# A change to a kernel

A Trainium2 kernel in Tile. Each change is traced through the code before it is run; then its result is given, and at the end why.

## The inputs

From the reference program:

~~~python
D_MODEL = 1024
BATCH = 1
SEQ = 256
DEPTH = 2
N_HEADS = 16
HEAD_DIM = D_MODEL // N_HEADS
CONV_WIDTH = 31
D_FF = ((8 * D_MODEL // 3) + 127) // 128 * 128
N_EXPERTS = 8
TOP_K = 2
Q_BLOCK = 128
EPS = 1e-6
N_A_LAYERS = (DEPTH + 1) // 2
N_B_LAYERS = DEPTH - N_A_LAYERS
N_DENSE = (DEPTH + 1) // 2
N_MOE = DEPTH // 2
FORGET_BIAS_MEAN = 2.0
N_MIXERS = 2
N_POOL_LAYERS = (DEPTH + 1) // 2
N_ATTN_LAYERS = DEPTH // 2
POOL_WINDOWS = (2, 4, 8, 16)
N_POOL_GROUPS = len(POOL_WINDOWS)
POOL_GC = D_MODEL // N_POOL_GROUPS
HEAD_DIM_2 = 64
N_HEADS_2 = D_MODEL // HEAD_DIM_2
N_KV_HEADS = 4
N_GROUPS = N_HEADS_2 // N_KV_HEADS
WINDOW = 128
BLOCK = 128
QKV_DIM = (N_HEADS_2 + 2 * N_KV_HEADS) * HEAD_DIM_2
D_FF_2 = 2816
CONV_W = 3
RMS_EPS = 1e-6
_drawn_inputs = setup_inputs
def setup_inputs(seed=0):
    out = dict(first_inputs(seed))
    for name, value in second_inputs(seed + 1).items():
        if name != "x":
            out[name + "_2"] = value
    return out
def setup_inputs(seed=0):
    import zlib
    import numpy as np
    out = dict(_drawn_inputs(seed))
    spreads = {}
    factors = {'pool_b_2': 2.817, 'attn_b_qkv_2': 4.136, 'ffn_conv_b_2': 3.291}
    for name, (base, spread) in spreads.items():
        noise = np.random.default_rng([zlib.crc32(name.encode()), seed]).standard_normal(out[name].shape)
        drawn = base * np.exp(spread * noise) if base else spread * noise
        out[name] = jnp.asarray(drawn.astype(out[name].dtype))
    for name, factor in factors.items():
        out[name] = (out[name] * factor).astype(out[name].dtype)
    return out
~~~

## The kernel

This version passes the check below. Parts that the changes do not touch are left out, as marked.

~~~python
import numpy as np
import concourse.bass as bass
import concourse.tile as tile
from concourse import mybir
F32 = mybir.dt.float32
F32R = mybir.dt.float32r
I32 = mybir.dt.int32
AF = mybir.ActivationFunctionType
ALU = mybir.AluOpType
AX = mybir.AxisListType
PSUM = bass.MemoryType.PSUM
P = 128
S = 256
D = 1024
NT = D // P
# ... lines 16 to 37 left out
CONST_C = [("bv", 256), ("dist", 384)]
# ... lines 39 to 44 left out
OFF_A, NA = offsets(CONST_A)
# ... lines 46 to 52 left out
def unit_plan():
# ... lines 54 to 59 left out
    def ffn(ph, gate, up, g0, u0, down):
        for p in range(NP_FF):
            u.append((ph, "col", gate, g0 + 256 * p))
            u.append((ph, "col", up, u0 + 256 * p))
            if p > 1:
                u.append((ph, "row", down, 256 * (p - 2)))
        for p in (NP_FF - 2, NP_FF - 1):
            u.append((ph, "row", down, 256 * p))
# ... lines 68 to 130 left out
def pack_weights(I):
# ... lines 132 to 145 left out
    for i, (_ph, kind, name, a) in enumerate(PLAN):
# ... lines 147 to 151 left out
        if kind == "both":
# ... lines 153 to 156 left out
            continue
# ... lines 158 to 160 left out
        elif kind == "colm":
            dst.reshape(P, 2, 8, P)[...] = w[:, a:a + 256].reshape(8, P, 2, P).transpose(1, 2, 0, 3)
        elif kind == "colq":
            n = 256 * a
            dst.reshape(P, 8, 256)[...] = w[:, cols[n:n + 256]].reshape(8, P, 256).transpose(1, 0, 2)
        elif kind == "half":
# ... lines 167 to 169 left out
        elif kind == "row":
            dst.reshape(P, 2, 1024)[...] = w[a:a + 256].reshape(2, P, 1024).transpose(1, 0, 2)
        elif kind == "rowq":
# ... lines 173 to 184 left out
def shape_constants():
    r = np.arange(P)
    out = {"ident": np.eye(P), "one": np.ones((P, P)),
# ... lines 188 to 198 left out
def pack_consts(I):
# ... lines 200 to 207 left out
    c.update({
        "gm0": vec(I["mix_norm"][0]), "gf0": vec(I["ffn_norm"][0]), "gkv": vec(I["kv_norm"]),
        "gm1": vec(I["mix_norm"][1]), "gf1": vec(I["ffn_norm"][1]), "gfin": vec(I["final_norm"]),
        "hm0": vec(I["norm_mix_2"][0]), "hf0": vec(I["norm_ffn_2"][0]),
# ... lines 212 to 220 left out
        "bf": np.concatenate([I["b_f"], np.zeros(P - 16, np.float32)])[:, None], "rb": rep(I["router_b"][0]),
# ... lines 222 to 227 left out
    a = np.concatenate([c[n] for n, _ in CONST_A], axis=1)
    b = np.concatenate([c[n] for n, _ in CONST_B], axis=1)
    late = np.concatenate([c[n] for n, _ in CONST_C] + [c["hrow"]], axis=1)
    return np.ascontiguousarray(a), np.ascontiguousarray(b), np.ascontiguousarray(late)
def pack(I):
    I = {k: np.asarray(v) for k, v in I.items()}
    ca, cb, cc = pack_consts(I)
    x = np.ascontiguousarray(I["x"][0].reshape(S, NT, P).transpose(2, 1, 0))
    return {"xt": x, "band": band_constants(), "ca": ca, "cb": cb, "cc": cc, "ws": pack_weights(I)}
class Stream:
    def __init__(self, nc, pools, ws, band, order, native):
# ... lines 239 to 241 left out
        self.nload = self.nh = self.nl = self.pos = 0
# ... lines 243 to 259 left out
    def load_halves(self, between):
        for i in range(2):
            self.raw[i] = self.rawp.tile([P, 2048], F32, name="raw")
        for m in range(2):
            for i in range(2):
                w = slice(1024 * m, 1024 * m + 1024)
# ... lines 266 to 269 left out
    def fill(self):
        while self.nload < len(self.order):
            if len(self.raw.keys() - self.beyond) < RAW_BUFS:
                self.load()
            elif self.spare:
# ... lines 275 to 282 left out
    def h(self, most=9):
        while most and self.nh < min(len(self.order), self.pos + HIGH_BUFS + self.over):
# ... lines 285 to 293 left out
    def l(self, most=9):
        while most and self.nl < min(self.nh, self.pos + LOW_BUFS + self.over):
            i = self.nl
            if i not in self.native:
                most -= 1
                raw = self.raw.pop(i)
                own = self.rooms.get(i)
                t = self.lo[i] = own() if own else self.lp.tile([P, 2048], F32R, name="wl")
                self.nc.vector.tensor_tensor(out=t, in0=raw, in1=self.hi[i].bitcast(F32), op=ALU.subtract)
                if self.lent and i in self.beyond:
                    self.spare.append(raw)
            self.nl += 1
        self.fill()
    def cur(self, ahead=0):
        i = self.pos + ahead
        return (self.raw[i], None) if i in self.native else (self.hi[i], self.lo[i])
    def adv(self):
        i = self.pos
        if i in self.native:
            self.raw.pop(i)
        else:
            self.hi.pop(i)
            self.lo.pop(i)
        self.pos += 1
        self.fill()
    def done(self):
        self.adv()
        self.h()
        self.l()
ALL = ("conv", "ffn", "att", "moe", "pool", "ffa", "at2", "ffb")
# ... lines 324 to 327 left out
class Builder:
    def __init__(self, tc, A, phases, ctx):
# ... lines 330 to 332 left out
        self.cp = ep(tc.tile_pool(name="consts", bufs=1))
# ... lines 334 to 337 left out
        self.wk = ep(tc.tile_pool(name="wk", bufs=2))
        self.sm = ep(tc.tile_pool(name="sm", bufs=3))
        self.dram = ep(tc.tile_pool(name="dram", bufs=1, space=bass.MemoryType.DRAM))
        self.ps = ep(tc.tile_pool(name="ps", bufs=4, space=PSUM))
        ep(tc.manual_schedule())
        self.x = self.cp.tile([P, NT, S], F32, name="x")
        self.ca = self.cp.tile([P, NA], F32, name="ca")
        self.cb = self.cp.tile([P, NB], F32, name="cb")
        nv = 8 * len(VECS)
        nc.sync.dma_start(out=self.ca[:, 0:nv], in_=A["ca"][:, 0:nv])
# ... lines 348 to 351 left out
        self.st = Stream(nc, (self.rawp, self.hp, self.lp), A["ws"], A["band"], order, native)
# ... lines 353 to 355 left out
        self.st.load_halves(lambda: nc.sync.dma_start(out=self.ca[:, nv:NA], in_=A["ca"][:, nv:NA]))
        self.st.fill()
        nc.sync.dma_start(out=self.cb, in_=A["cb"])
        self.ident = self.c("ident")
# ... lines 360 to 367 left out
    def c(self, name, i=0, n=None):
        if name in OFF_A:
            t, (o, w) = self.ca, OFF_A[name]
        elif name in OFF_C:
            t, (o, w) = self.cc, OFF_C[name]
        else:
            t, (o, w) = self.cb, OFF_B[name]
        if n is None:
            return t[:, o:o + w]
        return t[:, o + i:o + i + n]
    def big(self, dt, name):
        return self.b8.tile([P, 2048], dt, name=name, tag="b8")
    def bank(self, tag, dt=F32):
# ... lines 381 to 400 stand in the diff
        units = [self.st.cur(i) for i in range(len(acts))]
        for j in tiles:
            o = acc[j // 2][:, (j % 2) * S:(j % 2 + 1) * S]
            for i, (xh, xl) in enumerate(acts):
                H, L = units[i]
                for m in range(2):
                    w = slice(m * 1024 + j * P, m * 1024 + j * P + P)
                    a = slice(m * S, (m + 1) * S)
                    self.mm3(o, H[:, w], L[:, w], xh[:, a], xl[:, a],
                             first and i == 0 and m == 0 and j % 2 == 0, last and i == len(acts) - 1 and m == 1)
    def unit_down_rows(self, acc, acts, last, ts=range(2)):
        units = [self.st.cur(i) for i in range(len(acts))]
        for t in ts:
            for q in range(2):
                for i, (xh, xl) in enumerate(acts):
                    H, L = units[i]
                    for m in range(2):
                        a = slice(m * S + t * P, m * S + t * P + P)
                        w = slice(m * 1024 + q * 512, m * 1024 + q * 512 + 512)
                        self.mm3(acc[2 * t + q], xh[:, a], xl[:, a], H[:, w], L[:, w], False,
                                 last and i == len(acts) - 1 and m == 1)
    def rows_of_x(self, acc):
        for j in range(NT):
            for t in range(2):
                self.mm(acc[2 * t + j // 4][:, (j % 4) * P:(j % 4) * P + P], self.x[:, j, t * P:t * P + P],
                        self.ident, j % 4 == 0, False)
# ... lines 427 to 432 left out
    def rows(self, t, b):
# ... lines 434 to 442 left out
    def sums(self, total):
        ps = self.bank("g")
        for t in range(2):
            self.mm(ps[:, 2 * t:2 * t + 2], total[:, t * P:t * P + P], self.one[:, 0:2], True, True)
        return ps[:, 0:4:2]
    def plus(self, t, u):
        self.nc.vector.tensor_tensor(out=t, in0=t, in1=u, op=ALU.add)
        return t
    def fold(self, t):
        return self.plus(t[:, 0:S], t[:, S:2 * S])
# ... lines 453 to 456 left out
    def stats(self, total):
        return self.rstd(self.sums(total))
    def rsqrt(self, v, n=2):
# ... lines 460 to 464 left out
        for _ in range(3):
# ... lines 466 to 483 left out
    def bcast(self, r, name="rb", tag="g"):
        return self.bcast_out(self.bcast_mm(r, tag), name)
    def bcast_mm(self, r, tag):
        ps = self.bank(tag)
        for t in range(2):
            self.mm(ps[:, t * P:(t + 1) * P], r[:, t:t + 1].to_broadcast([P, P]), self.ident, True, True)
        return ps
    def bcast_out(self, ps, name="rb"):
        rb = self.wk.tile([P, S], F32, name=name, tag="rb")
        self.nc.scalar.activation(out=rb, in_=ps[:, :S], func=AF.Copy)
        return rb
    def rb2(self, rb):
        return rb[:, None, :].to_broadcast([P, 2, S])
    def v2(self, t):
        return t.rearrange("p (a s) -> p a s", a=2)
    def square(self, b):
        sq = self.wk.tile([P, 512], F32, name="sq", tag="w1", bufs=4)
        self.nc.scalar.activation(out=sq, in_=self.x2(b), func=AF.Square)
        return sq
    def gained_h(self, b, gain, xs):
        for j in (2 * b, 2 * b + 1):
            self.nc.scalar.activation(out=xs[0][:, j * S:(j + 1) * S], in_=self.x[:, j, :], func=AF.Copy,
                                      scale=self.c(gain, j, 1))
    def gained_l(self, b, gain, xs):
        for j in (2 * b, 2 * b + 1):
            w = slice(j * S, (j + 1) * S)
            self.nc.vector.scalar_tensor_tensor(xs[1][:, w], self.x[:, j, :], self.c(gain, j, 1),
                                                xs[0][:, w].bitcast(F32), op0=ALU.mult, op1=ALU.subtract)
    def added(self, acc, bias=None):
        def upd(b):
            if bias is None:
                self.nc.vector.tensor_tensor(out=self.x2(b), in0=self.x2(b), in1=acc[b], op=ALU.add)
                return
            for j in (2 * b, 2 * b + 1):
                self.nc.vector.scalar_tensor_tensor(
# ... lines 519 to 525 stand in the diff
            if upd is not None:
                upd(b)
            if xs:
# ... lines 529 to 539 stand in the diff
            self.st.l(1)
        return xs, total
    def conv(self):
        nc, st = self.nc, self.st
        W = TAPS - 1 + S
        xg = self.big(F32, "xg")
        self.table(AF.Sigmoid)
        sqs = []
        for b in range(4):
            sqs.append(self.square(b))
# ... lines 550 to 552 left out
            if b:
                self.plus(sqs[0], sqs[b])
        total = self.fold(sqs[0])
# ... lines 556 to 561 left out
        def product(ps, unit, m, x, ks=range(NT)):
            for k in ks:
                w = m * 1024 + k * P
                self.mm(ps[:, m * S:(m + 1) * S], unit[:, w:w + P], x[:, k * S:(k + 1) * S], k == 0, k == NT - 1)
        diags = []
        def diag(p, k0):
            dg = self.big(F32, "dg")
            n = min(8, PE_TAPS[p] - k0)
            def one(k):
                for m in range(2):
                    i = m * n + k
                    nc.scalar.activation(out=dg[:, i * P:(i + 1) * P], in_=self.ident, func=AF.Copy,
# ... lines 574 to 576 left out
        def taps_pe(p, dgs, up):
            ps = self.bank("g")
# ... lines 579 to 588 left out
        def glu(p, gps, aps, up, m):
            w = slice(m * S, (m + 1) * S)
            t = self.wk.tile([P, S], F32, name="gs")
            g, a = gps[:, w], aps[:, w]
            if p == 0:
                nc.vector.tensor_tensor(out=t, in0=g, in1=rb, op=ALU.mult)
                a = self.wk.tile([P, S], F32, name="us")
                nc.vector.tensor_tensor(out=a, in0=aps[:, w], in1=rb, op=ALU.mult)
# ... lines 597 to 600 left out
        def tap_act(p, up, i):
            k = PE_TAPS[p] + i
            d = self.rows(cc, p) if i == 0 else self.wk.tile([P, 512], F32, name="pr", tag=("sg", "us")[i % 2])
# ... lines 604 to 610 left out
            if i:
                nc.gpsimd.tensor_tensor(out=self.rows(cc, p), in0=self.rows(cc, p), in1=d, op=ALU.add)
# ... lines 613 to 622 left out
        def taps_add(p, *banks):
            for ps in banks:
                nc.vector.tensor_tensor(out=self.rows(cc, p), in0=self.rows(cc, p), in1=ps, op=ALU.add)
# ... lines 626 to 636 left out
        def centre(b):
            nc.vector.tensor_tensor(out=self.v2(self.rows(cc, b)), in0=self.v2(self.rows(cc, b)),
                                    in1=self.rb2(mub), op=ALU.subtract)
        def squares(b):
            sq[b] = self.wk.tile([P, 512], F32, name="csq", tag="y4", bufs=3)
            nc.scalar.activation(out=sq[b], in_=self.rows(cc, b), func=AF.Square)
        def steps(p, up, done=0):
# ... lines 644 to 651 left out
        ups, accs = [], []
        dgs = {2: [diag(2, 0)]}
        left = None
        for p in range(4):
            gps, aps = self.bank("g"), self.bank("g")
            ups.append(padded())
            accs.append([self.bank("acc") for _ in range(2)])
            up = ups[p]
            if p == 0:
                gate, lin = st.cur()[0], st.cur(1)[0]
                product(gps, gate, 0, xg, range(4))
                r = self.stats(total)
                product(gps, gate, 0, xg, range(4, NT))
                rb = self.bcast(r)
                product(aps, lin, 0, xg)
                glu(p, gps, aps, up, 0)
                for b in range(4):
                    nc.vector.tensor_tensor(out=self.v2(self.rows(xr, b)), in0=self.v2(self.rows(xg, b)),
                                            in1=self.rb2(rb), op=ALU.mult)
# ... lines 671 to 673 left out
                product(gps, gate, 1, xg)
                st.adv()
                product(aps, lin, 1, xg)
                st.adv()
                glu(p, gps, aps, up, 1)
                left = steps(p, up, early)
                continue
            for ps in (gps, aps):
                unit = st.cur()[0]
                for m in range(2):
                    product(ps, unit, m, xr)
                st.adv()
            for fs, n in zip(left, AHEAD[p - 1]):
                emit(fs, n)
            for m in range(2):
                glu(p, gps, aps, up, m)
            if p == 1:
                dgs[3] = [diag(3, k) for k in (0, 8)]
            if p == 3:
                left = [fs + gs for fs, gs in zip(left, steps(p, up))]
                continue
            for fs in left:
                emit(fs)
            left = steps(p, up)
# ... lines 698 to 701 left out
        mps = self.bank("g")
        for b in range(2):
            token_sums(mps, 0, self.rows(cc, b), b == 0, b == 1)
        mean = self.sm.tile([P, 2], F32, name="mu")
        nc.vector.tensor_scalar(mean, mps[:, 0:4:2], 2.0 / D, None, op0=ALU.mult)
        cps = taps_pe(2, dgs[2], ups[2])
        rps = self.bcast_mm(mean, "g")
        emit(left[0], 8)
        mub = self.bcast_out(rps, "mub")
        emit(left[0])
        lps = taps_pe(3, dgs[3], ups[3])
# ... lines 713 to 729 left out
        ss = self.bank("acc")
        token_sums(ss, 0, self.rows(cc, 2), True, False)
        token_sums(ss, 4, sq[0], False, False)
        for col, t in ((0, self.rows(cc, 3)), (4, sq[3])):
            half = self.wk.tile([P, S], F32, name="half", tag="rb")
# ... lines 735 to 747 left out
        rb = self.bcast_mm(r, "g")
# ... lines 749 to 752 left out
        def low(b):
            nc.vector.tensor_tensor(out=self.rows(sl, b), in0=self.rows(cc, b),
                                    in1=self.rows(sh, b).bitcast(F32), op=ALU.subtract)
        for b in range(4):
            w = self.v2(self.rows(cc, b))
            nc.vector.tensor_tensor(out=w, in0=w, in1=self.rb2(rb[:, 0:S]), op=ALU.mult)
# ... lines 759 to 763 left out
            nc.scalar.activation(out=self.rows(sh, b), in_=self.rows(cc, b), func=AF.Copy)
# ... lines 765 to 767 left out
            elif b > 1:
                low(b - 1)
        low(3)
        st.h()
        st.l()
        acc = self.acc_new()
        for p in range(2):
            self.unit_down(acc, [(self.rows(sh, p), self.rows(sl, p))], p == 0, False)
            st.done()
        self.unit_down(acc, [(self.rows(sh, p), self.rows(sl, p)) for p in (2, 3)], False, True)
# ... lines 778 to 784 stand in the diff
        def scaled(ps, name):
            t = self.wk.tile([P, 512], F32, name=name)
            nc.vector.tensor_tensor(out=self.v2(t), in0=self.v2(ps), in1=self.rb2(rb), op=ALU.mult)
            st.h()
            st.l()
            return t
        def convolved(ps, tile0, name):
            W = S + 2
            up = self.wk.tile([P, 2 * W], F32, name="cu", tag="w1", bufs=4)
            u3 = up.rearrange("p (a w) -> p a w", a=2)
            nc.gpsimd.memset(u3[:, :, 0:2], 0.0)
            nc.vector.tensor_tensor(out=u3[:, :, 2:W], in0=self.v2(ps), in1=self.rb2(rb), op=ALU.mult)
            o = self.wk.tile([P, 512], F32, name=name)
            for m in range(2):
                nc.scalar.activation(out=o[:, m * S:(m + 1) * S], in_=up[:, m * W:m * W + S], func=AF.Identity,
                                     scale=self.c(f"fw{conv}", 3 * (tile0 + m), 1),
                                     bias=self.c(f"fb{conv}", tile0 + m, 1))
            st.h()
            st.l()
            for k in (1, 2):
                for m in range(2):
                    q = o[:, m * S:(m + 1) * S]
                    nc.vector.scalar_tensor_tensor(q, up[:, m * W + k:m * W + k + S],
                                                   self.c(f"fw{conv}", 3 * (tile0 + m) + k, 1), q,
                                                   op0=ALU.mult, op1=ALU.add)
            return o
        def gate_out(p, gps):
            t = scaled(gps, "gs") if conv is None else convolved(gps, 22 + 2 * p, "gs")
            sg = self.wk.tile([P, 512], F32, name="sg")
            nc.scalar.activation(out=sg, in_=t, func=AF.Silu)
# ... lines 815 to 823 stand in the diff
                r = self.stats(total)
                st.l()
                ups = self.unit_B("g", xs)
                rb = self.bcast(r)
                sg = gate_out(p, gps)
            st.adv()
            u = scaled(ups, "us") if conv is None else convolved(ups, 2 * p, "us")
            nc.vector.tensor_tensor(out=u, in0=u, in1=sg, op=ALU.mult)
            ah, al = self.parts()
            nc.scalar.activation(out=ah, in_=u, func=AF.Copy)
            if len(pend) == 2:
                if acc is None:
                    acc = self.acc_new()
                    if rows:
                        self.rows_of_x(acc)
                if rows:
# ... lines 840 to 842 left out
                st.adv()
# ... lines 844 to 847 left out
        if rows:
            for t in range(2):
                self.unit_down_rows(acc, pend, True, (t,))
                rows(t, acc[2 * t:2 * t + 2])
            return None
        self.unit_down(acc, pend, False, True)
        st.adv()
        st.adv()
        return acc
    def unit_A(self, ps, xs, t, k0, nk, n, first, last):
        H, L = self.st.cur()
        for k in range(nk):
            a = slice((k0 + k) * S + t * P, (k0 + k) * S + t * P + P)
            w = slice(k * n, (k + 1) * n)
            self.mm3(ps, xs[0][:, a], xs[1][:, a], H[:, w], L[:, w], first and k == 0, last and k == nk - 1)
    def scaled_rows(self, ps, dst, rb):
        self.nc.vector.tensor_tensor(out=self.v2(dst), in0=self.v2(ps), in1=self.rb2(rb), op=ALU.mult)
    def gates_f(self, xs, rb, wfh, wfl):
        nc = self.nc
        ps = self.bank("g")
        for k in range(NT):
            a = slice(k * S, (k + 1) * S)
            w = slice(16 * k, 16 * k + 16)
            self.mm3(ps[:16, :S], wfh[:, w], wfl[:, w], xs[0][:, a], xs[1][:, a], k == 0, k == NT - 1)
        z = self.wk.tile([16, S], F32, name="fz", tag="w1", bufs=4)
        nc.vector.tensor_tensor(out=z, in0=ps[:16, :S], in1=rb[:16, :], op=ALU.mult)
# ... lines 874 to 880 left out
    def gates_cum_a(self, lt):
        nc = self.nc
        ps = self.bank("g")
        for t in range(2):
            nc.tensor.transpose(ps[:, 16 * t:16 * t + 16], lt[:, t * P:(t + 1) * P], self.ident[:16, :16])
# ... lines 886 to 888 left out
    def gates_cum_b(self, ls):
        nc = self.nc
        tri = self.c("triu")
        ps = self.bank("g")
# ... lines 893 to 899 left out
        pt = self.bank("g")
# ... lines 901 to 908 left out
    def gates_rows(self, dram, pair):
        t = self.wk.tile([P, 512], F32, name="ck", tag=("us", "sg")[pair % 2])
        src = dram[2 * pair:2 * pair + 2, :].rearrange("h s -> (h s)")[None, :].to_broadcast([P, 512])
        self.nc.gpsimd.dma_start(out=t, in_=src)
        return t
    def att_scores(self, q, qo, kt, ko, g, bias, top, low, sinks=None):
        nc = self.nc
        w = (slice(0, P), slice(P, 384))
        ss, tops, dens = [], {}, {}
        def score(i):
            half = slice(64 * (i % 2), 64 * (i % 2) + 64)
            ps = self.bank("g")
# ... lines 921 to 956 left out
    def softmax_exp(self, s, nm, sink):
        nc = self.nc
        d = self.sm.tile([P, 2], F32, name="den", bufs=4)
        for t in range(2):
            w = slice(0, P) if t == 0 else slice(P, 384)
# ... lines 962 to 968 left out
    def att_transpose(self, s, pt, tag):
        nc = self.nc
        ps = self.bank(tag)
        nc.tensor.transpose(ps[:, 0:P], s[:, 0:P], self.ident)
        nc.tensor.transpose(ps[:, P:S], s[:, P:S], self.ident)
        nc.tensor.transpose(ps[:, S:384], s[:, S:384], self.ident)
        nc.scalar.activation(out=pt, in_=ps[:, 0:384], func=AF.Copy)
    def att_values(self, pts, v, vo):
        ps = self.bank("g")
        for i in range(4):
            half = slice(64 * (i % 2), 64 * (i % 2) + 64)
# ... lines 980 to 985 left out
    def att1(self, upd):
        nc, st = self.nc, self.st
# ... lines 988 to 990 left out
        nc.scalar.activation(out=self.identr, in_=self.ident, func=AF.Copy)
        nc.scalar.activation(out=self.cmaskr, in_=self.c("cmask"), func=AF.Copy)
        kv, total = self.residual(upd, "gkv")
# ... lines 994 to 997 left out
        pss = []
        for p in range(4):
            pss.append(self.unit_B("g", kv, p == 0))
            st.adv()
            if p == 0:
                r = self.stats(total)
                st.l()
                continue
            if p == 1:
                rb = self.bcast(r)
                self.scaled_rows(pss[0], self.rows(kt, 0), rb)
# ... lines 1009 to 1012 left out
            self.scaled_rows(pss[p], self.rows(kt, p), rb)
            st.h()
            st.l()
            if p == 1:
                lt = self.gates_f(kv, rb, wfh, wfl)
# ... lines 1018 to 1023 left out
        def v_unit(c, half):
            if half == 0:
                vps[c] = [self.bank("acc") for _ in range(2)]
            for t in range(2):
                self.unit_A(vps[c][t], kv, t, 4 * half, 4, 512, half == 0, half == 1)
            st.adv()
# ... lines 1030 to 1033 left out
        def q_unit(g, tag):
            ps = self.unit_B("g", mx)
            st.adv()
            q = self.wk.tile([P, 512], F32, name="gs")
            nc.vector.scalar_tensor_tensor(self.v2(q), self.v2(ps), HEAD_SCALE, self.rb2(rb),
                                           op0=ALU.mult, op1=ALU.mult)
            return q
        def bias(h, ps):
# ... lines 1042 to 1046 left out
            for t in range(2):
                w = slice(0, P) if t == 0 else slice(P, 384)
# ... lines 1049 to 1058 left out
    def att_core(self, order, q_unit, v_unit, scores, values):
        st = self.st
        q, ss, pts, os, acc = {}, {}, {}, {}, None
        for what in order:
# ... lines 1063 to 1076 left out
            elif what[0] == "t":
                pts[g] = []
                for i in range(4):
                    if i % 2 == 0:
                        pair = self.wk.tile([P, 768], F32, name="pt", tag="y4", bufs=3)
# ... lines 1082 to 1100 left out
    def router(self, upd, gather_start):
        nc = self.nc
        self.ahead()
        hh, hl = self.big(F32R, "hh"), self.big(F32R, "hl")
# ... lines 1105 to 1143 left out
        def rows(q, t):
            return slice(1024 * t + 512 * q, 1024 * t + 512 * q + 512)
        for q in range(2):
            for t in range(2):
                nc.scalar.activation(out=hh[:, rows(q, t)], in_=hps[t, q], func=AF.Copy, scale=r[:, t:t + 1])
        def low(q):
            for t in range(2):
                w = rows(q, t)
                nc.vector.scalar_tensor_tensor(hl[:, w], hps[t, q], r[:, t:t + 1], hh[:, w].bitcast(F32),
                                               op0=ALU.mult, op1=ALU.subtract)
        sel = self.sm.tile([P, 16], F32, name="sel", bufs=1)
        gate = self.sm.tile([P, 16], F32, name="gate", bufs=1)
# ... lines 1156 to 1166 left out
        nc.vector.tensor_scalar(sel, rank, 1.5, None, op0=ALU.is_lt)
        pps = self.bank("g")
        strict = self.c("strict")
        for t in range(2):
            o = pps[:, 8 * t:8 * t + 8]
            self.mm(o, strict, sel[:, 8 * t:8 * t + 8], True, t == 0)
            if t:
                self.mm(o, self.one, sel[:, 0:8], False, True)
        cps = self.bank("g")
        self.mm(cps[:, 0:8], self.one, sel[:, 0:8], True, False)
        self.mm(cps[:, 0:8], self.one, sel[:, 8:16], False, True)
        low(0)
        pos = self.sm.tile([P, 16], F32, name="pos", bufs=1)
        nc.vector.tensor_copy(out=pos, in_=pps[:, 0:16])
        gather_start(0, sel, pos)
# ... lines 1182 to 1186 left out
        def gates():
            for t in range(2):
# ... lines 1189 to 1194 left out
                nc.vector.scalar_tensor_tensor(ex, ex, 1.0, sel[:, 8 * t:8 * t + 8], op0=ALU.mult, op1=ALU.mult,
# ... lines 1196 to 1198 left out
                nc.vector.tensor_scalar(gate[:, 8 * t:8 * t + 8], ex, rd, None, op0=ALU.mult)
        return hh, hl, sel, gate, pos, gates
    def moe(self, upd):
        nc, st = self.nc, self.st
        iota = self.c("iota")
        xg = {}
        def gather_start(p, sel, pos):
            m = self.wk.tile([P, 512], F32R, name="selm", tag="us")
            for t in range(2):
                for i in range(2):
                    e = 8 * t + 2 * p + i
                    nc.vector.tensor_scalar(m[:, t * S + i * P:t * S + i * P + P], iota, pos[:, e:e + 1],
                                            sel[:, e:e + 1], op0=ALU.is_equal, op1=ALU.mult)
            xg[p] = (self.big(F32R, "xgh"), self.big(F32R, "xgl"), m)
        def gather_mm(p, b, ps, which):
            m = xg[p][2]
            for i in which:
                for jj in range(2):
                    j = 2 * b + jj
                    for t in range(2):
                        self.mm(ps[:, jj * S:(jj + 1) * S], (hh, hl)[i][:, 1024 * t + j * P:1024 * t + j * P + P],
                                m[:, t * S:(t + 1) * S], i + jj + t == 0, i + t == 2)
        def gather_out(p, b, ps):
            h, l, _m = xg[p]
            for jj in range(2):
                j = 2 * b + jj
                w, o, g = slice(j * S, (j + 1) * S), ps[:, jj * S:(jj + 1) * S], self.c("gf1", j, 1)
                nc.scalar.activation(out=h[:, w], in_=o, func=AF.Copy, scale=g)
                nc.vector.scalar_tensor_tensor(l[:, w], o, g, h[:, w].bitcast(F32), op0=ALU.mult, op1=ALU.subtract)
        def gather_step(p, b):
            ps = self.bank("acc")
            gather_mm(p, b, ps, (0, 1))
            gather_out(p, b, ps)
        def gates_pos(e):
            sg = self.wk.tile([P, S], F32, name="sgt", tag="w1", bufs=4)
            for t in range(2):
                c = 8 * t + e
                nc.vector.tensor_scalar(sg[:, t * P:(t + 1) * P], iota, pos[:, c:c + 1], gate[:, c:c + 1],
                                        op0=ALU.is_equal, op1=ALU.mult)
            return sg
        def gates_T(sg):
            ps = self.bank("acc")
            for t in range(2):
                nc.tensor.transpose(ps[:, t * P:(t + 1) * P], sg[:, t * P:(t + 1) * P], self.ident)
            g = self.sm.tile([P, 1], F32, name="gsl", bufs=2)
            o = self.wk.tile([P, S], F32R, name="selT", tag="rb")
            nc.scalar.activation(out=sg, in_=ps[:, :S], func=AF.Copy, accum_out=g)
            nc.vector.tensor_scalar(o, ps[:, :S], 0.0, None, op0=ALU.is_gt)
            return o, g
        def outputs(yps, g):
            h = self.wk.tile([P, 1024], F32R, name="yh", tag="y4", bufs=3)
            ls = []
            for q in range(2):
                w = slice(512 * q, 512 * q + 512)
                l = self.wk.tile([P, 512], F32R, name="yl", tag="w1", bufs=4)
                nc.scalar.activation(out=h[:, w], in_=yps[q], func=AF.Copy, scale=g)
                nc.vector.scalar_tensor_tensor(l, yps[q], g, h[:, w].bitcast(F32), op0=ALU.mult, op1=ALU.subtract)
                ls.append(l)
            return h, ls
        def scatter_mm(y, selT, b):
            ps = self.bank("acc")
# ... lines 1260 to 1266 left out
        def scatter(y, selT):
            for b in range(4):
                self.plus(self.x2(b), scatter_mm(y, selT, b))
        def unit_rows(ps, xh, xl, e):
            for u in range(2):
                H, L = st.cur()
                for k in range(4):
                    kk = u * 4 + k
                    a = slice(kk * S + (e % 2) * P, kk * S + (e % 2) * P + P)
                    w = slice(k * 512, (k + 1) * 512)
                    self.mm3(ps, xh[:, a], xl[:, a], H[:, w], L[:, w], kk == 0, kk == NT - 1)
                st.adv()
# ... lines 1279 to 1281 left out
        hh, hl, sel, gate, pos, gates = self.router(upd, gather_start)
        for q in range(2):
            ps = [self.bank("acc") for _ in range(2)]
# ... lines 1285 to 1293 left out
        yps = None
        todo = []
        def down(ah, al, e, c, ahead=True):
            nonlocal yps
            if c == 0:
                yps = [self.bank("acc") for _ in range(2)]
            nm = 4 if c < 5 else 2
            for u in range(nm // 2):
                H, L = st.cur()
                for mm in range(2):
                    m = 2 * u + mm
                    a = slice(m * P, (m + 1) * P)
                    first = c == 0 and m == 0
                    last = c == 5 and m == nm - 1
                    for q in range(2):
                        w = slice(mm * 1024 + q * 512, mm * 1024 + q * 512 + 512)
                        self.mm3(yps[q], ah[:, a], al[:, a], H[:, w], L[:, w], first, last)
                if ahead:
                    st.done()
                else:
                    st.adv()
# ... lines 1315 to 1318 left out
            if c == 5:
                todo.append((outputs(yps, sgT[e][1]), sgT[e][0]))
        def transposed(a, n):
            ps = self.bank("acc")
            for m in range(n // P):
                nc.tensor.transpose(ps[:, m * P:(m + 1) * P], a[:, m * P:(m + 1) * P], self.ident)
# ... lines 1325 to 1328 left out
        for i, (e, c) in enumerate(seq):
            n = 512 if c < 5 else 256
            xh, xl, _m = xg[e // 2]
            gps = self.bank("g")
            unit_rows(gps, xh, xl, e)
            g = self.wk.tile([P, 512], F32, name="gs")
            nc.scalar.activation(out=g[:, :n], in_=gps[:, :n], func=AF.Silu)
# ... lines 1336 to 1347 left out
            if e + 1 < NE:
                if e % 2 == 1:
                    if c == 0:
                        gather_start(e // 2 + 1, sel, pos)
                    if 1 <= c <= 4:
                        gather_step(e // 2 + 1, c - 1)
            if c < 5:
                ups = self.bank("g")
                unit_rows(ups, xh, xl, e)
                ups = ups[:, 0:n]
            else:
                ups = gps[:, n:2 * n]
            a = self.wk.tile([P, 512], F32, name="sg")
            nc.vector.tensor_tensor(out=a[:, :n], in0=ups, in1=g[:, :n], op=ALU.mult)
            st.h()
            st.l()
            if act is not None:
                down(ah, al, *seq[i - 1], ahead=i < len(seq) - 1)
            else:
                gates()
                self.pool_begin()
                self.pos2 = self.sm.tile([P, 16], F32, name="pos2", bufs=1)
                nc.vector.tensor_scalar(self.pos2, pos, -float(P), None, op0=ALU.add)
# ... lines 1371 to 1380 stand in the diff
        pss = {}
        def begin(b):
            pss[b] = mm(b)
        def upd(b):
            if b not in pss:
                begin(b)
            self.plus(self.x2(b), pss[b])
        upd.begin = begin
        return upd
    def overflow(self, hh, hl, sel, gate, pos):
# ... lines 1391 to 1395 left out
        ow, used = [self.big(F32, "ow") for _ in range(2)], []
        def expert(e):
            m = self.wk.tile([P, S], F32R, name="selm", tag="us")
            sg = self.wk.tile([P, S], F32, name="sgt", tag="w1", bufs=4)
            for t in range(2):
                pc = pos2[:, bass.ds(e + 8 * t, 1)]
                nc.vector.tensor_scalar(m[:, t * P:(t + 1) * P], iota, pc, sel[:, bass.ds(e + 8 * t, 1)],
                                        op0=ALU.is_equal, op1=ALU.mult)
                nc.vector.tensor_scalar(sg[:, t * P:(t + 1) * P], iota, pc, gate[:, bass.ds(e + 8 * t, 1)],
# ... lines 1405 to 1411 stand in the diff
                    for t in range(2):
                        for h in (hh, hl):
                            self.mm(ps[:, i * P:(i + 1) * P], h[:, 1024 * t + j * P:1024 * t + j * P + P],
                                    m[:, t * P:(t + 1) * P], n == 0, n == 3)
                            n += 1
                for i in range(4):
# ... lines 1418 to 1429 stand in the diff
                src = ws[bass.ds(e * EXP_UNITS + (base + 6 * c + part), 1), :, :].rearrange("o p n -> (o p) n")
                nc.sync.dma_start(out=w, in_=src)
                return w
            for c in range(6):
                n = 512 if c < 5 else 256
                res = []
                for which in range(2 if c < 5 else 1):
                    ps = self.bank("g")
                    for u in range(2):
                        w = unit(c, which * 2 + u)
                        for k in range(4):
                            kk = u * 4 + k
                            self.mm(ps, xg[:, kk * P:(kk + 1) * P], w[:, k * 512:(k + 1) * 512],
                                    kk == 0, kk == NT - 1)
# ... lines 1444 to 1448 left out
                ps = self.bank("g")
                for k in range(n // P):
                    nc.tensor.transpose(ps[:, k * P:(k + 1) * P], g[:, k * P:(k + 1) * P], self.ident)
                a = self.wk.tile([P, 512], F32, name="sg")
                nc.vector.tensor_copy(out=a[:, :n], in_=ps[:, :n])
                for u in range(n // S):
                    w = unit(c, (4 if c < 5 else 2) + u)
                    for k in range(2):
                        for q in range(2):
                            self.mm(yps[q], a[:, (2 * u + k) * P:(2 * u + k + 1) * P],
# ... lines 1459 to 1461 left out
            for q in range(2):
                nc.vector.tensor_copy(out=y[:, 512 * q:512 * q + 512], in_=yps[q])
            for b in range(4):
                ps = self.bank("g")
# ... lines 1466 to 1474 left out
    def pool_begin(self):
# ... lines 1476 to 1479 left out
        nc.vector.tensor_tensor(out=self.gg, in0=self.c("gfin"), in1=self.c("hm0"), op=ALU.mult)
# ... lines 1481 to 1483 left out
        nc.vector.tensor_tensor(out=og[:, :, 1], in0=self.c("gfin"), in1=self.c("gfin"), op=ALU.mult)
    def pool(self, upd0):
        nc, st = self.nc, self.st
        if not hasattr(self, "gg"):
            self.pool_begin()
        band = st.cur()[0]
        H, L = st.cur(1)
        xh, xl = self.big(F32R, "xh"), self.big(F32R, "xl")
        ss = self.bank("acc")
        zps, sqs = [], []
        def squares(b):
            for m in range(2):
                j = 2 * b + m
                for t in range(2):
                    self.mm(ss[:, 2 * t:2 * t + 2], sqs[b][:, m * S + t * P:m * S + t * P + P],
                            self.og[:, 2 * j:2 * j + 2], j + t == 0, j == NT - 1)
        def mixed(b):
            ps = self.bank("g")
            for t in range(2):
                for k in range(2):
                    a = slice((2 * b + k) * S + t * P, (2 * b + k) * S + t * P + P)
                    w = slice((2 * b + k) * 256, (2 * b + k) * 256 + 256)
                    self.mm3(ps[:, t * S:(t + 1) * S], xh[:, a], xl[:, a], H[:, w], L[:, w], k == 0, k == 1)
            zps.append(ps)
        def lows(b):
            for j in (2 * b, 2 * b + 1):
                w = slice(j * S, (j + 1) * S)
                nc.vector.scalar_tensor_tensor(xl[:, w], self.x[:, j, :], self.gg[:, j:j + 1],
                                               xh[:, w].bitcast(F32), op0=ALU.mult, op1=ALU.subtract)
        st.over = 2
# ... lines 1514 to 1516 left out
        for b in range(4):
# ... lines 1518 to 1522 left out
            sqs.append(self.square(b))
# ... lines 1524 to 1530 left out
        lows(3)
        st.h(1)
        st.l(1)
        v = self.sm.tile([P, 4], F32, name="vv")
        nc.vector.tensor_scalar(v[:, 0:2], ss[:, 0:4:2], 1.0 / D, EPS, op0=ALU.mult, op1=ALU.add)
        nc.vector.tensor_scalar(v[:, 2:4], ss[:, 1:4:2], 1.0 / D, None, op0=ALU.mult)
        nc.vector.scalar_tensor_tensor(v[:, 2:4], v[:, 0:2], EPS, v[:, 2:4], op0=ALU.mult, op1=ALU.add)
        r = self.rsqrt(v, 4)
        for b in (1, 2, 3):
            mixed(b)
# ... lines 1541 to 1553 stand in the diff
                f = 2 * b * S + m * P
# ... lines 1555 to 1562 stand in the diff
        mix = {}
        def mixer(b):
            mix[b] = self.wk.tile([P, 512], F32, name="mix", tag="y4", bufs=3)
            for m in range(2):
# ... lines 1567 to 1585 stand in the diff
        self.cc = self.big(F32, "cc")
        nc.sync.dma_start(out=self.cc[:, 0:NC], in_=self.A["cc"][:, 0:NC])
        xs, total = self.residual(upd, "hm1")
        kt = self.big(F32, "kt")
        v = self.big(F32, "v")
        v3 = v[:, 0:512].rearrange("p (t n) -> p t n", t=2)
        bq8 = self.sm.tile([P, 8], F32, name="bq8", bufs=1)
        nc.vector.tensor_scalar(bq8, self.c("bq"), HEAD_SCALE, None, op0=ALU.mult)
        ps = self.unit_B("g", xs, True)
        st.adv()
        r = self.stats(total)
        st.l()
        rb = []
        def bcast():
            rb.append(self.bcast(r))
            self.scaled_rows(ps, kt[:, 0:512], rb[0])
            for m in range(2):
                o = kt[:, m * S:(m + 1) * S]
                nc.scalar.activation(out=o, in_=o, func=AF.Identity, bias=self.c("bk", m, 1))
        def v_unit():
            ps = self.bank("acc")
            for t in range(2):
                self.unit_A(ps[:, t * S:(t + 1) * S], xs, t, 0, NT, 256, True, True)
            st.adv()
# ... lines 1610 to 1612 left out
        def q_unit(u, tag):
            ps = self.unit_B(tag, xs)
            if u == 0:
                bcast()
            st.adv()
            q = self.wk.tile([P, 512], F32, name="gs")
            self.scaled_rows(ps, q, rb[0])
# ... lines 1620 to 1642 left out
    def final(self, t, acc):
# ... lines 1644 to 1654 left out
        for q in range(2):
            o = self.wk.tile([P, 512], F32, name="o", tag=("us", "sg")[q])
# ... lines 1657 to 1659 left out
    def run(self):
        st, ph = self.st, self.phases
# ... lines 1662 to 1664 left out
        upd = None
        if "conv" in ph:
            upd = self.added(self.conv(), "cbo")
        if "ffn" in ph:
            upd = self.added(self.ffn(*self.residual(upd, "gf0")))
        if "att" in ph:
            upd = self.added(self.att1(upd))
        if "moe" in ph:
            upd = self.moe(upd)
# ... lines 1674 to 1680 stand in the diff
            parts = self.residual(upd, "hf1")
            self.final_begin()
            self.ffn(*parts, 1, self.final)
            return
        if upd is not None:
            for b in range(4):
                upd(b)
        self.nc.sync.dma_start(out=self.A["out"], in_=self.x)
def kernel(**inputs):
    import concourse.bacc as _bacc
# ... lines 1691 to 1701 left out
~~~

## The check

Each version is built for the chip and then run in the instruction-level simulator with its race detector on. The run must end, and the outputs must be finite and agree with the reference within bounds. A version can fail by a data race, a semaphore race, a deadlock, NaN or inf, wrong values, a read of memory that it has not written, or a refusal by the build. The simulator fills memory that was never written with NaN and refuses most reads of bytes that still belong to an earlier tile. Tile gives a tile its slot at its first write; tiles of one tag take their slots in the order in which the code first writes them, while other ready work may be reordered; a deadlock over slots is found when the kernel is built. The race detector takes semaphore waits and drains, with what follows from them, as order. Queue order serves between TensorE's matmuls and transposes, except in the row-tile case below; on another engine it does not order a compute instruction's write after an earlier compute instruction's read, whatever the distance. It also counts as data races, when nothing orders them, two engines on one PSUM bank and 32-partition quadrant, reads included; two matmuls from different row tiles of one tiling mode into one bank and quadrant; and two Pool instructions in which different Q7 cores both read or both write the same 16 partitions, the cores being counted from each operand's start partition. A wait on an engine's compute instruction covers its earlier compute instructions. Most reads of SBUF or PSUM bytes last written under another tensor's name are refused, padding included.

## Change 1, to the kernel above

~~~diff
--- before.py
+++ after.py
@@ -381,20 +381,40 @@
         return self.ps.tile([P, 512], dt, name="ps_" + tag, tag=tag)
     def mm(self, out, lhsT, rhs, start, stop):
         self.nc.tensor.matmul(out, lhsT, rhs, start=start, stop=stop, skip_group_check=True)
+    def junk(self, n, tag="g"):
+        ps = self.bank(tag)
+        for _ in range(n):
+            self.mm(ps[:, 0:S], self.ident, self.ca[:, 0:S], True, True)
     def mm3(self, out, lh, ll, rh, rl, start, stop):
         self.mm(out, lh, rh, start, False)
         self.mm(out, lh, rl, False, False)
         self.mm(out, ll, rh, False, stop)
     def unit_B(self, tag, xs, fresh=False):
+        if fresh:
+            return self.units_fresh(tag, xs, 1)[0]
         H, L = self.st.cur()
         ps = self.bank(tag)
-        steps = [(m, k) for k in range(NT) for m in range(2)] if fresh else [(m, k) for m in range(2) for k in range(NT)]
-        for m, k in steps:
+        for m in range(2):
             o = ps[:, m * S:(m + 1) * S]
-            w = slice(k * 256 + m * P, k * 256 + m * P + P)
+            for k in range(NT):
+                w = slice(k * 256 + m * P, k * 256 + m * P + P)
+                a = slice(k * S, (k + 1) * S)
+                self.mm3(o, H[:, w], L[:, w], xs[0][:, a], xs[1][:, a], k == 0, k == NT - 1)
+        return ps
+    def units_fresh(self, tag, xs, n):
+        units = [self.st.cur(i) for i in range(n)]
+        pss = [self.bank(tag) for _ in range(n)]
+        for k in range(NT):
             a = slice(k * S, (k + 1) * S)
-            self.mm3(o, H[:, w], L[:, w], xs[0][:, a], xs[1][:, a], k == 0 and not (fresh and m), k == NT - 1)
-        return ps
+            each = [(ps[:, m * S:(m + 1) * S], H[:, k * 256 + m * P:k * 256 + m * P + P],
+                     L[:, k * 256 + m * P:k * 256 + m * P + P], k + m == 0)
+                    for ps, (H, L) in zip(pss, units) for m in range(2)]
+            for o, h, l, start in each:
+                self.mm(o, h, xs[0][:, a], start, False)
+                self.mm(o, l, xs[0][:, a], False, False)
+            for o, h, l, start in each:
+                self.mm(o, h, xs[1][:, a], False, k == NT - 1)
+        return pss
     def acc_new(self):
         return [self.bank("acc") for _ in range(4)]
     def unit_down(self, acc, acts, first, last, tiles=range(NT)):
@@ -519,7 +539,7 @@
                     self.x[:, j, :], acc[b][:, (j % 2) * S:(j % 2 + 1) * S],
                     self.c(bias, j, 1), self.x[:, j, :], op0=ALU.add, op1=ALU.add)
         return upd
-    def residual(self, upd, gain):
+    def residual(self, upd, gain, late=False):
         xs = (self.big(F32R, "xh"), self.big(F32R, "xl")) if gain else None
         sqs = []
         for b in range(4):
@@ -529,11 +549,17 @@
                 self.gained_h(b, gain, xs)
                 if b:
                     self.gained_l(b - 1, gain, xs)
+            if late:
+                continue
             if b > 1:
                 self.plus(sqs[0], sqs[b - 1])
             sqs.append(self.square(b))
         if xs:
             self.gained_l(3, gain, xs)
+        if late:
+            sqs = [self.square(b) for b in range(4)]
+            for b in (1, 2):
+                self.plus(sqs[0], sqs[b])
         total = self.fold(self.plus(sqs[0], sqs[3]))
         if xs:
             self.st.h()
@@ -778,7 +804,7 @@
         st.adv()
         st.adv()
         return acc
-    def ffn(self, xs, total, conv=None, rows=None):
+    def ffn(self, xs, total, conv=None, rows=None, pair=False):
         nc, st = self.nc, self.st
         acc = None
         rb = None
@@ -815,9 +841,19 @@
             return sg
         pend = []
         for p in range(NP_FF):
-            gps = self.unit_B("g", xs, p == 0)
-            st.adv()
-            if p:
+            if p == 0 and pair:
+                gps, ups = self.units_fresh("g", xs, 2)
+                st.adv()
+                r = self.stats(total)
+                st.l()
+                rb = self.bcast(r)
+                sg = gate_out(p, gps)
+            else:
+                gps = self.unit_B("g", xs, p == 0)
+                st.adv()
+            if p == 0 and pair:
+                pass
+            elif p:
                 sg = gate_out(p, gps)
                 ups = self.unit_B("g", xs)
             else:
@@ -1371,10 +1407,11 @@
                 self.most = nc.values_load(self.cnt[0:1, 8:9], min_val=0, max_val=S)
             act = (a, n)
         ah, al = transposed(*act)
+        self.overflow(hh, hl, sel, gate, pos)
         st.h(1)
         st.l(1)
         down(ah, al, *seq[-1], ahead=False)
-        self.overflow(hh, hl, sel, gate, pos)
+        self.junk(3)
         y, w = todo.pop()
         return self.last_scatter(lambda b: scatter_mm(y, w, b))
     def last_scatter(self, mm):
@@ -1405,7 +1442,7 @@
                                         op0=ALU.is_equal, op1=ALU.mult)
             xg = self.wk.tile([P, 1024], F32, name="xg2", tag="y4", bufs=3)
             for q in range(2):
-                ps = self.bank("acc")
+                ps = self.bank("g")
                 for i in range(4):
                     j = 4 * q + i
                     n = 0
@@ -1418,12 +1455,12 @@
                     j = 4 * q + i
                     nc.vector.tensor_scalar(xg[:, j * P:(j + 1) * P], ps[:, i * P:(i + 1) * P],
                                             self.c("gf1", j, 1), None, op0=ALU.mult)
-            ps = self.bank("acc")
+            ps = self.bank("g")
             for t in range(2):
                 nc.tensor.transpose(ps[:, t * P:(t + 1) * P], sg[:, t * P:(t + 1) * P], self.ident)
             sgT = self.wk.tile([P, S], F32, name="sgT", tag="rb")
             nc.vector.tensor_copy(out=sgT, in_=ps[:, :S])
-            yps = [self.bank("acc") for _ in range(2)]
+            yps = [self.bank("g") for _ in range(2)]
             def unit(c, part):
                 w = ow[len(used) % 2]
                 used.append(w)
@@ -1541,13 +1578,24 @@
         z = self.big(F32, "z")
         outs = []
         rps = self.bcast_mm(r, "acc")
-        for b in range(4):
+        def evict(b):
             for t in range(2):
                 o, i = z[:, (2 * b + t) * S:(2 * b + t + 1) * S], zps[b][:, t * S:(t + 1) * S]
                 if t:
                     nc.vector.tensor_scalar(o, i, r[:, 2 + t:3 + t], None, op0=ALU.mult)
                 else:
                     nc.scalar.activation(out=o, in_=i, func=AF.Copy, scale=r[:, 2 + t:3 + t])
+        def normed(b):
+            for j in (2 * b, 2 * b + 1):
+                nc.vector.scalar_tensor_tensor(self.x[:, j, :], self.x[:, j, :], self.c("gfin", j, 1), rb1,
+                                               op0=ALU.mult, op1=ALU.mult)
+        for b in (0, 1):
+            evict(b)
+        rb1 = self.bcast_out(rps)
+        normed(0)
+        for b in (2, 3):
+            evict(b)
+        for b in range(4):
             ps = self.bank("acc")
             c, n = BANDS[b], P + (2 << b)
             for m in range(2):
@@ -1555,8 +1603,6 @@
                 self.mm(ps[:, m * S:m * S + n], z[:, f:f + P], band[:, c:c + n], m == 0, False)
                 self.mm(ps[:, m * S + P:(m + 1) * S], z[:, f + S:f + S + P], band[:, c + n:c + n + P], False, True)
             outs.append(ps)
-            if b == 1:
-                rb1 = self.bcast_out(rps)
         st.over = 0
         st.adv()
         st.adv()
@@ -1567,19 +1613,13 @@
                 j = 2 * b + m
                 nc.scalar.activation(out=mix[b][:, m * S:(m + 1) * S], in_=outs[b][:, m * S:(m + 1) * S],
                                      func=AF.Identity, scale=self.c("psc", j, 1), bias=self.pbs[:, j:j + 1])
-        def normed(b):
-            for j in (2 * b, 2 * b + 1):
-                nc.vector.scalar_tensor_tensor(self.x[:, j, :], self.x[:, j, :], self.c("gfin", j, 1), rb1,
-                                               op0=ALU.mult, op1=ALU.mult)
         def upd(b):
             if b < 3:
                 mixer(b + 1)
+            if b:
+                normed(b)
             self.plus(self.x2(b), mix[b])
-            if b < 2:
-                normed(b + 2)
         mixer(0)
-        for b in range(2):
-            normed(b)
         return upd
     def att2(self, upd):
         nc, st = self.nc, self.st
@@ -1674,7 +1714,7 @@
         if "pool" in ph:
             upd = self.pool(upd)
         if "ffa" in ph:
-            upd = self.added(self.ffn(*self.residual(upd, "hf0"), 0))
+            upd = self.added(self.ffn(*self.residual(upd, "hf0", True), 0, pair=True))
         if "at2" in ph:
             upd = self.added(self.att2(upd))
         if "ffb" in ph:
~~~

### Trace

1. The hunks in order.
- H1: adds `junk(n, tag="g")`, one PSUM tile of tag g, n matmuls `ident` by `ca[:, 0:256]`. `unit_B(fresh)` delegates to the new `units_fresh`, which takes n stream units and n banks.
- H2, H3: `residual(late)` emits the four squares (tag w1, bufs=4) after the updates.
- H4, H5: `ffn(pair)` computes `gps, ups` together at p = 0; banks of tag g, stream positions.
- H6: `overflow` moves ahead of the last `down`; `junk(3)` follows that `down`.
- H7, H8: in `expert`, the gather bank, the transpose bank and the two `yps` move from tag acc to tag g.
- H9 to H11: `pool` reorders `evict`, `bcast_out(rps)` and `normed`.
- H12: phase "ffa" uses `late` and `pair`.

2. `units_fresh`, accumulation flags. The start flag is `k + m == 0`, so each bank gets one start, at k = 0, m = 0. The Trainium skill, "PSUM — Partial Sum Buffer", states that a first matmul clears the written-bits of the whole bank on the quadrants it writes, and that a later matmul overwrites where the bit is clear. At k = 0: m = 0 writes columns 0:256 with start; m = 1 finds 256:512 clear and overwrites, then adds. At k = 4 and k = 7 everything adds. The page warns against a second start in one bank; with n = 2 the second start lands in `pss[1]`, a different bank. The terms are h·xh, l·xh, h·xl, the same three as `mm3`. Values are kept.

3. `residual(late)`. For b = 0..3 the loop skips the squares. Then `sqs` takes four w1 tiles, which fit bufs=4 if no older w1 tile needs a later reader. `pool` made its w1 squares earlier and their readers are `squares(b)` matmuls, emitted in `pool`. The sum is sq0+sq1+sq2, then +sq3, as before. All squares read x after `upd(3)`, the final value.

4. `ffn(pair)`, stream. `units_fresh` reads `st.cur(1)`, hence `self.hi[pos+1]` and `self.lo[pos+1]`. Is `lo[pos+1]` present? `residual` ends with `st.h()` and `st.l(1)`, which makes one low only. LOW_BUFS and the `self.st` calls in lines 1663 to 1664 and around `pool` are not fully printed, so this cannot be settled; `conv` uses `cur(1)` after a full `st.l()`. A missing entry would stop the trace in Python. Position count: one `st.adv()` in the branch and the common one later, two units as before.

5. `ffn(pair)`, tag g with 4 slots. `gps`, `ups`, then `sums` takes the third and `bcast_mm` the fourth. The peak is at most four, as in the old order (gps, sums, ups, bcast). At p = 1 `gps` waits for a release whose readers were already emitted. This closes.

6. `pool`. Old order per block: `normed(b)` then `plus(x2(b), mix[b])`. New: `normed(0)` before, and `upd(b)` runs `normed(b)` for b = 1, 2, 3 ahead of the plus. Each block is normed once before its add. `rb1` (tag rb, bufs=2) is last read in `upd(3)` inside `residual`, before `bcast(r)` of ffa takes another rb tile. Tag acc: `ss`, `rps`, four `outs`; `rps` is now read before any `outs` is written, which eases the count. `normed(0)` overwrites x[:, 0:2] after `lows` and `square` read it; Tile tracks that write-after-read.

7. `junk(3)`. Operands are fp32 SBUF, `ca` fully loaded by the two DMAs, K = 128, N = 256, output within one bank. The tile has no reader; its release depends on its three writers. If `ca[:, 0:256]` is finite nothing propagates, and nothing reads the result in any case.

8. `overflow` moved before the last `down`. At that point the outer `yps` of expert NE−1 hold two acc slots, which explains the move off acc. The overflow adds into x and the pending scatter adds later; addition order alone changes. Tag y4 (3 slots): `xg2` and `y` inside `expert`, while `outputs` for the last expert is now allocated afterwards. Tags of `ah, al` from `parts()` are left out; if they shared "sg" or "us" with the expert's tiles there would be pressure, which the printed lines do not show.

9. Tag g inside `expert`, 4 slots. Gather: two banks, each read into `xg` and released. Transpose bank: read into `sgT`, released. `yps`: two tiles declared, slots taken at first write, which is the first `self.mm(yps[q], ...)` at c = 0.
- c = 0: gate bank G0, up bank U0, transpose bank T0 are written, three slots. G0 and U0 are read in lines 1444 to 1448 to form `g`, T0 by the copy into `a`. Then yps[0] takes the fourth slot and yps[1] takes G0's slot once released; its readers precede.
- c = 1..4: yps hold two slots until the copies into `y`. G and U take the other two. T must wait for G's or U's release, which depends on the activation and product in lines 1444 to 1448, emitted before the transposes that need `g`. So G and U are freed and T gets a slot.
- c = 5: one bank for both halves, then T; fits.
- After: `y` copies free yps; four scatter banks follow, each consumed.
Slots come from a free pool in Tile, not a fixed rotation, so long-lived yps do not block a particular slot. The peak is exactly four.

10. Tag g at the entry of `overflow`. Does an outer g tile stay live across the block? The last trip's `gps` (c = 5) is read by the Silu and by the product into `a`, both before `transposed`. `cps` and `pps` were read in `router`. `overflow` is presumably a runtime loop or conditional on `self.most` (lines 1466 to 1474 left out), scheduled as a unit; all outer g readers are emitted before it, so all four slots can be free. With fewer than four, it would deadlock.

11. The outer `yps` accumulation group stays open across the overflow block. Its banks are acc banks; overflow now starts groups only in g banks, and live tiles do not share a bank, so its written-bits are intact. The last `down` then adds without start, c = 5.

12. Stream across the block. `st.h(1)` and `st.l(1)` now follow `overflow`; `down` still sees them before `st.cur()`. The `ow` tiles (tag b8) are taken while `hh`, `hl` and `xg[3]` exist; `xg[3]` readers are all emitted before, as in the old order. The b8 count is left out.

13. Weighing. No printed line gives a certain fault. The riskiest new access is the two `yps` on tag g beside G, U and T, closed by the reading of G and U before `nc.tensor.transpose(ps[:, k * P:(k + 1) * P], g[...])`. The remaining doubts are a slot deadlock around the moved `overflow` and `lo[pos+1]` in `pair`, both resting on unprinted lines. The forecast is a pass, with deadlock as the likeliest alternative.

Verdict before the run: it passes the check (chance of passing: 62 in 100).

### Result

The version passed the check.

## Why change 1 passed

A near version deadlocked:

~~~text
DeadlockException: Deadlock detected!
Tile sg_10656 (needed by I-10542, BassTileConditionalBlock from kernel.py::1507) is waiting for a slot of tag 'sg' (without tag= or offset=, a tile's tag is its name) of pool 'wk' (bufs=2); only 1 of that tag's slots is held (by sg_10508), but this control-flow block can't start until as many are free as its body uses.
If the tiles on a line above must be live at the same time, raise bufs= for their tag or give some of them another tag.
  line 1738, in kernel: with _tile.TileContext(nc) as tc:
~~~

From that version to this one:

~~~diff
--- before.py
+++ after.py
@@ -1407,6 +1407,6 @@
                 self.most = nc.values_load(self.cnt[0:1, 8:9], min_val=0, max_val=S)
             act = (a, n)
+        ah, al = transposed(*act)
         self.overflow(hh, hl, sel, gate, pos)
-        ah, al = transposed(*act)
         st.h(1)
         st.l(1)
~~~

The deciding place was tag "sg" of pool `wk` (bufs=2) at the entry of the moved `overflow`. The last trip of the `moe` loop writes `a = self.wk.tile([P, 512], F32, name="sg")` and keeps it in `act = (a, n)`. Its printed reader is the transposes in `transposed(*act)`. Inside the block, `expert` allocates its own `a` with `name="sg"` once per c, six times.

The deciding rule comes from the message: a control-flow block cannot start until as many slots of a tag are free as its body uses. One slot was held and the block still waited, so the body counts both slots.

In the near version `transposed(*act)` stood after `self.overflow(...)`. `sg_10508`, likely that last `a`, could be released only after the block, while `sg_10656`, likely the expert's `a`, needed the block to start. Each waited on the other, and the build reported the deadlock.

In this version `ah, al = transposed(*act)` precedes the block, so `a` is released first and both slots are free. The kernel before the change had the same protection, since `overflow` came after `transposed` and the last `down`. The pass also shows that `ah, al`, live across the block for `down`, hold no slot the block needs; `parts()` is not printed.

On a chip. No chip run of this version is shown, and a pass in the simulator leaves that open.

The trace in hindsight. The forecast was right, but it named tag g as the riskiest place, while the near version broke on tag "sg". Steps 8 and 10 came closest: step 10 tested block entry for g only, and step 8 asked about "sg" only for `ah, al`, never for the outer `a`, which `transposed(*act)` releases.

Step 4 has no printed support for "`conv` uses `cur(1)` after a full `st.l()`": no `st.l()` is printed in `conv` before `st.cur(1)[0]`, and `conv` takes only the first of the pair there, so it says nothing about `lo[pos+1]`. Step 8 is wrong that "addition order alone changes": `self.overflow(...)` stands before `last_scatter` in both versions, and no printed line changes the order of the additions into x.

Steps 4, 8, 10 and 12 rested on left-out lines; step 9 guessed the readers of G and U. The pass settles that `lo[pos+1]` existed and that tags g, y4, sg, us and b8 fit.

To carry over. When a conditional block is moved earlier in a Tile kernel, list every tag its body allocates, name-derived tags included, and check that each outer tile of those tags has its last reader before the block or that bufs covers both it and the body's count.
